# A change to a kernel

A Trainium2 kernel in raw Bass. Each change is traced through the code before it is run; then its result is given, and at the end why.

## The inputs

From the reference program:

~~~python
D_MODEL = 2048
BATCH = 1
SEQ = 128
DEPTH = 1
DEC_BATCH = 1
DEC_SEQ = 256
PAST_LEN = 128
GRID_W = 64
D_MIX = D_MODEL
SSD_WIDTH = D_MIX // 2
SSD_HEAD_DIM = 64
SSD_HEADS = SSD_WIDTH // SSD_HEAD_DIM
SSD_GROUPS = 2
SSD_STATE = 128
SSD_CONV_W = 5
SSD_CHUNK = 128
SSD_CONV_CH = SSD_WIDTH + 2 * SSD_GROUPS * SSD_STATE
RWKV_WIDTH = D_MIX - SSD_WIDTH
RWKV_HEAD_DIM = 64
RWKV_HEADS = RWKV_WIDTH // RWKV_HEAD_DIM
DECAY_LORA = 64
ICLR_LORA = 64
GATE_LORA = 160
N_SSD_IN = 2 * SSD_WIDTH + 2 * SSD_GROUPS * SSD_STATE + 2 * SSD_HEADS
N_RWKV_IN = 3 * RWKV_WIDTH + 2 * DECAY_LORA + ICLR_LORA + GATE_LORA
N_IN = N_SSD_IN + N_RWKV_IN
RWKV_SPLITS = [RWKV_WIDTH, 2 * RWKV_WIDTH, 3 * RWKV_WIDTH, 3 * RWKV_WIDTH + DECAY_LORA,
               3 * RWKV_WIDTH + 2 * DECAY_LORA, 3 * RWKV_WIDTH + 2 * DECAY_LORA + ICLR_LORA]
N_EXPERTS = 16
EC_CAPACITY = 2
EXPERT_FF = 1024
N_MOD = 6
NORM_EPS = 1e-6
GN_EPS = 64e-5
DECAY_SCALE = 0.606531
POS_BASE = 10000.0
~~~

The reference program's inputs, by name, type and shape:

~~~text
x_prompt: float32 [1, 128, 2048]
x_sample: float32 [1, 256, 2048]
state_ssd_fwd: float32 [1, 1, 16, 64, 128]
state_ssd_bwd: float32 [1, 1, 16, 64, 128]
state_rwkv_fwd: float32 [1, 1, 16, 64, 64]
state_rwkv_bwd: float32 [1, 1, 16, 64, 64]
c: float32 [1, 2048]
c_ctx: float32 [2048]
w_ada: float32 [1, 2048, 12288]
b_ada: float32 [1, 12288]
norm_mix_g: float32 [1, 2048]
norm_ffn_g: float32 [1, 2048]
w_in: float32 [1, 2048, 6016]
w_out: float32 [1, 2048, 2048]
ssd_conv_w: float32 [1, 5, 1536]
ssd_conv_b: float32 [1, 1536]
ssd_A_log: float32 [1, 2, 16]
ssd_dt_bias: float32 [1, 2, 16]
ssd_D: float32 [1, 16]
ssd_norm_g: float32 [1, 1024]
rwkv_mu: float32 [1, 3424]
rwkv_w0: float32 [1, 2, 1024]
rwkv_w_up: float32 [1, 2, 64, 1024]
rwkv_a0: float32 [1, 1024]
rwkv_a_up: float32 [1, 64, 1024]
rwkv_g_up: float32 [1, 160, 1024]
rwkv_k_k: float32 [1, 1024]
rwkv_k_a: float32 [1, 1024]
rwkv_r_k: float32 [1, 16, 64]
rwkv_ln_g: float32 [1, 1024]
rwkv_ln_b: float32 [1, 1024]
router_w: float32 [1, 2048, 16]
exp_w_gate: float32 [1, 16, 2048, 1024]
exp_w_up: float32 [1, 16, 2048, 1024]
exp_w_down: float32 [1, 16, 1024, 2048]
final_norm_g: float32 [2048]
~~~

## The kernel

This version passes the check below. Parts that the changes do not touch are left out, as marked.

~~~python
import math
from contextlib import ExitStack
import numpy as np
import concourse.bass as bass
from concourse import mybir
F32 = mybir.dt.float32
F32R = mybir.dt.float32r
ALU = mybir.AluOpType
ACT = mybir.ActivationFunctionType
AX = mybir.AxisListType
P = 128
D = 2048
KC = D // P
LC, LS = 128, 256
T = LC + LS
TILES = T // P
GRID_W = 64
HEADS = 16
HD = 64
PAIRS = HEADS // 2
N_SSD_IN = 2592
N_EXP = 16
FF = 1024
CAPC, CAPS = 2 * LC // N_EXP, 2 * LS // N_EXP
SLOTS = CAPC + CAPS
EPS, GN_EPS = 1e-6, 64e-5
DECAY = 0.606531
Q = 64
NCH = T // Q
COND, CCTX = 96, 112
G_MIX, G_FFN, G_FIN, CONV_W, CONV_B, G_SSD = 128, 144, 160, 176, 236, 248
# ... lines 32 to 34 left out
CONST = {}
def constants():
# ... lines 37 to 49 left out
        before = (s < u) if d == 0 else (s > u)
        after = (s > u) if d == 0 else (s < u)
# ... lines 52 to 67 left out
    for name, n in (("row", LS // GRID_W), ("col", GRID_W)):
        ang = (np.arange(n, dtype=f)[:, None] * freqs[None, :]).astype(f)
        table = np.concatenate([np.sin(ang), np.cos(ang)], -1).astype(f)
        pieces[name] = table.T.reshape(KC // 2, P, n).transpose(1, 0, 2).reshape(P, -1)
    at = 0
# ... lines 73 to 76 left out
def ahead(eng, S, *names):
    for name in names:
        eng.sem_inc(S(name), 1)
class Link:
    def __init__(self, eng, sem, base=0):
        self.eng, self.sem, self.base, self.n = eng, sem, base, 0
    def __call__(self, ins):
        ins.then_inc(self.sem, 1)
        self.n += 1
        self.eng.wait_ge(self.sem, self.base + self.n)
def program(nc, I, O, table, stop="all"):
    ctx = ExitStack()
    sem = {}
    def S(name):
        if name not in sem:
            sem[name] = nc.alloc_semaphore(name)
        return sem[name]
# ... lines 94 to 97 left out
    def sb(stack, name, shape, dt=F32):
        return stack.enter_context(nc.sbuf_tensor(name, shape, dt))
    with ctx:
        ps = [ctx.enter_context(nc.psum_tensor(f"bank{n}", [P, 512], F32)) for n in range(8)]
        cst = sb(ctx, "cst", [P, CONST["row"][0]])
        par = sb(ctx, "par", [P, 352])
        modT = sb(ctx, "modT", [P, 96, 2])
        gain = sb(ctx, "gain", [P, 2, KC, 2])
        xT = sb(ctx, "xT", [P, KC, T])
        def C(name, p0=0, p1=P):
            a, b = CONST[name]
            return cst[p0:p1, a:b]
        env = dict(nc=nc, I=I, O=O, table=table, S=S, sb=sb, ps=ps, cst=cst, par=par, modT=modT, gain=gain, xT=xT, C=C)
        setup(**env)
        if stop == "ada":
            return
        with ExitStack() as mix:
            mixed = sb(mix, "mixed", [P, KC, T])
# ... lines 116 to 122 stand in the diff
                reuse_semaphores()
                rwkv(**env, hT=hT, mixed=mixed, lora=lora)
            reuse_semaphores()
            if stop == "rwkv":
                return
            project_out(**env, mixed=mixed)
        if stop == "mix":
            return
        with ExitStack() as ffn:
# ... lines 132 to 134 left out
            gates = sb(ffn, "gates", [2 * SLOTS, D])
# ... lines 136 to 139 left out
def setup(nc, I, O, table, S, sb, ps, cst, par, modT, gain, xT, C):
    RING, HL = 8, 4
    with ExitStack() as st:
# ... lines 143 to 151 left out
        loaded = [S(f"ada_loaded{n}") for n in range(RING)]
        w_ada = I["w_ada"].rearrange("l (q c p) n -> p (l q) c n", p=P, c=4)
        block = st.enter_context(nc.Block())
        @block.sync
        def _(sp):
            def rows_in(t, r0, src):
                n, m = src.shape
                sp.dma_start(rows[r0:r0 + n, t, 0:m], src).then_inc(S("rows_in"), 16)
            at = CONST["row"][0]
            sp.dma_start(cst[:], table[:, 0:at]).then_inc(S("cst_in"), 16)
            sp.dma_start(grid[:], table[:, at:]).then_inc(S("grid_in"), 16)
# ... lines 163 to 182 left out
            def load(i, n):
                sp.dma_start(raw[:, n], w_ada[:, n % 4, :, bass.ds(i * 1024 + (n // 4) * 512, 512)]).then_inc(loaded[n], 16)
            for n in range(RING):
                load(0, n)
            with sp.Fori(1, 12) as i:
                for n in range(RING):
                    sp.wait_ge(S("ada_lo"), i * RING + n - RING + 1)
# ... lines 190 to 192 left out
        def _(pool):
            pool.sem_inc(S("ada_used"), HL)
            nc.gpsimd.memset(rows[64:96, 2, :], 0.0).then_inc(S("rows_zero"), 1)
        @block.tensor
        def _(pe):
# ... lines 198 to 217 left out
            def body(i, prev):
                for n in range(RING):
                    g, q = n // 4, n % 4
                    pe.wait_ge(S("ada_lo"), i * RING + n + 1)
# ... lines 222 to 235 left out
        def _(act):
            act.wait_ge(S("par_done"), 1)
            nc.scalar.activation(cs[:, 1], par[:, COND:COND + 32].rearrange("p (a k) -> p a k", a=2), ACT.Sigmoid).then_inc(S("cond_sig"), 1)
            def row_out(i, g):
                act.wait_ge(S("ada_used"), i * RING + 4 * g + 4 + HL)
                nc.scalar.copy(arow[:, g], ps[3 + g][0:4, :]).then_inc(S("ada_row"), 1)
            def body(i, prev):
                for n in range(RING):
                    act.wait_ge(loaded[n], (i + 1) * 16)
                    act.wait_ge(S("ada_used"), i * RING + n + 1)
                    nc.scalar.copy(hi[:, n % HL], raw[:, n]).then_inc(S("ada_hi"), 1)
                    if n == 1 and prev:
                        row_out(i - 1, 1)
                    if n == 5:
                        row_out(i, 0)
            body(0, False)
            with act.Fori(1, 12) as i:
                body(i, True)
            row_out(11, 1)
        @block.vector
        def _(dve):
            link = Link(dve, S("setup_dve"))
            dve.wait_ge(S("par_T"), 1)
            nc.vector.tensor_copy(par[:, 0:NPAR], ps[0][:, 0:NPAR]).then_inc(S("par_done"), 1)
# ... lines 260 to 266 left out
            for t in range(TILES):
                for q in range(4):
                    g = 4 * t + q
                    dve.wait_ge(S("xT_in"), g + 1)
                    src = ps[1 + g % 2][:].rearrange("p (k r c) -> p k r c", k=4, r=2)
                    dst = xT[:, 4 * q:4 * q + 4, t * P:(t + 1) * P].rearrange("p k (r c) -> p k r c", r=2)
                    if t == 0:
                        ins = nc.vector.tensor_copy(dst, src)
                    elif q < 2:
                        pos = grid[:, 0:nrow].rearrange("p (k r) -> p k r", r=4)[:, 4 * q:4 * q + 4, 2 * (t - 1):2 * t]
                        ins = nc.vector.tensor_tensor(dst, src, pos.unsqueeze(3).to_broadcast([P, 4, 2, 64]), ALU.add)
                    else:
                        pos = grid[:, nrow:].rearrange("p (k c) -> p k c", c=64)[:, 4 * q - 8:4 * q - 4, :]
                        ins = nc.vector.tensor_tensor(dst, src, pos.unsqueeze(2).to_broadcast([P, 4, 2, 64]), ALU.add)
                    ins.then_inc(S("xT_out"), 1)
            with dve.Fori(0, 12) as i:
                for n in range(RING):
                    dve.wait_ge(S("ada_hi"), i * RING + n + 1)
                    nc.vector.tensor_tensor(lo[:, n % HL], raw[:, n], hi[:, n % HL].bitcast(F32), ALU.subtract).then_inc(S("ada_lo"), 1)
            dve.wait_ge(S("ada_col"), 24)
            link(nc.vector.tensor_tensor(modT[:], ps[5][:, 0:192].rearrange("p (k a) -> p k a", a=2),
                                         par[:, 0:96].unsqueeze(2).to_broadcast([P, 96, 2]), ALU.add))
# ... lines 289 to 331 stand in the diff
        link(nc.vector.scalar_tensor_tensor(acc[:], cin[:, t:t + 388], taps(t), acc[:], ALU.mult, ALU.add))
    nc.vector.scalar_tensor_tensor(acc[:], cin[:, 4:392], taps(4), acc[:], ALU.mult, ALU.add).then_inc(S(tag + "conv"), 1)
def ssd(nc, I, O, table, S, sb, ps, cst, par, modT, gain, xT, C, hT, mixed, lora):
    w_in = I["w_in"].rearrange("l (k p) n -> p (l k) n", p=P)
    with ExitStack() as st:
        B = sb(st, "B", [P, 2, T])
        Cm = sb(st, "Cm", [P, 2, T])
        Btok = sb(st, "Btok", [P, 2, TILES, P])
        BC = sb(st, "BC", [P, 2, TILES, P])
        cum = sb(st, "cum", [HEADS, 2, T])
        ea = sb(st, "ea", [HEADS, 2, T])
        r7 = sb(st, "r7", [HEADS, 7])
        tokq = sb(st, "tokq", [P, 3, 2, TILES, HEADS])
# ... lines 345 to 357 stand in the diff
        reset = sb(st, "reset", [HEADS, 2, T])
# ... lines 359 to 380 stand in the diff
            nc.gpsimd.memset(lp[:], 0.0).then_inc(S("pads_zero"), 1)
        @block.tensor
        def _(pe):
# ... lines 384 to 391 stand in the diff
                if n >= 2:
                    pe.wait_ge(S("bc_in"), n - 1)
                project(1 + n, ps[2 + n % 2][:, 0:T], 0, P, S("bc_proj"))
# ... lines 395 to 398 left out
            for g in range(2):
                pe.wait_ge(S("bc_ready"), 4)
                for t in range(TILES):
                    mm = pe.transpose(ps[6][:, t * P:(t + 1) * P], B[:, g, t * P:(t + 1) * P], C("ident"))
                mm.then_inc(S("btok_in"), 1)
                for t in range(TILES):
# ... lines 405 to 419 stand in the diff
            nc.scalar.activation(q[:, 1], q[:, 1], ACT.Exp, scale=-1.0).then_inc(S("dt_exp"), 1)
            act.wait_ge(S("pads_zero"), 1)
            for n in range(4):
                act.wait_ge(S("bc_proj"), n + 1)
                if n >= 2:
                    act.wait_ge(S("bc_conv"), n - 1)
                nc.scalar.copy(cin[:, n % 2, 2:130], ps[2 + n % 2][:, 0:LC])
                nc.scalar.copy(cin[:, n % 2, 134:390], ps[2 + n % 2][:, LC:T]).then_inc(S("bc_in"), 1)
                act.wait_ge(S("bc_conv"), n + 1)
                nc.scalar.activation(sig[:], acc[:], ACT.Sigmoid, bias=par[:, CONV_B + 8 + n:CONV_B + 9 + n]).then_inc(S("bc_sig"), 1)
            for n in range(4):
                act.wait_ge(S("lora_proj"), n + 1)
                b = ps[4 + n % 2][0:LW[n]]
                nc.scalar.copy(lp[0:LW[n], n, 1:129], b[:, 0:LC])
                nc.scalar.copy(lp[0:LW[n], n, 130:386], b[:, LC:T]).then_inc(S("lora_in"), 1)
            for g in range(2):
                act.wait_ge(S("btok_in"), g + 1)
                nc.scalar.copy(Btok[:, g], ps[6][:, 0:T].rearrange("p (t n) -> p t n", t=TILES)).then_inc(S("btok_out"), 1)
                act.wait_ge(S("bcm_in"), g + 1)
                nc.scalar.copy(BC[:, g], ps[7][:, 0:T].rearrange("p (t n) -> p t n", t=TILES)).then_inc(S("btok_out"), 1)
            act.wait_ge(S("lora_mixed"), 4)
            nc.scalar.activation(lora[:, 0], lora[:, 0], ACT.Tanh)
            nc.scalar.activation(lora[:, 2:4], lora[:, 2:4], ACT.Sigmoid)
            act.wait_ge(S("cum_ready"), 2)
            nc.scalar.activation(ea[:], cum[:], ACT.Exp)
            nc.scalar.activation(r7[:, 0:6], q[:, 0, :, 0:3], ACT.Exp)
# ... lines 446 to 451 stand in the diff
            link(nc.vector.memset(lora[:, 3], 0.0))
            dve.wait_ge(S("A_exp"), 1)
            dve.wait_ge(S("dt_proj"), 2)
            for d in range(2):
                link(nc.vector.tensor_scalar(dt[:, d], ps[d][0:HEADS, 0:T], small[:, 2 + d:3 + d], None, ALU.add))
            nc.vector.scalar_tensor_tensor(q[:, 1], dt[:], -1.0, dt[:], ALU.mult, ALU.max).then_inc(S("dt_abs"), 1)
            dve.wait_ge(S("dt_exp"), 1)
            link(nc.vector.tensor_scalar(q[:, 2], q[:, 1], 2.0, None, ALU.add))
            link(nc.vector.reciprocal(q[:, 2], q[:, 2]))
# ... lines 461 to 481 left out
            for n in range(4):
# ... lines 483 to 488 left out
                nc.vector.scalar_tensor_tensor(out[:, LC:T], acc[:, 132:388], b, sig[:, 132:388], ALU.add, ALU.mult).then_inc(S("bc_ready"), 1)
                dve.wait_ge(S("bc_ready"), n + 1)
            for n in range(4):
                m = par[:, MU + LMU[n]:MU + LMU[n] + 1]
                link(nc.vector.tensor_scalar(mu[:, 0, n:n + 1], m, -1.0, 1.0, ALU.mult, ALU.add))
                link(nc.vector.tensor_scalar(mu[:, 1, n:n + 1], m, 0.5, None, ALU.mult))
            for n in range(4):
# ... lines 496 to 499 left out
                for c0, c1, skip in ((0, LC, 0), (LC, T, 1)):
                    ins = nc.vector.scalar_tensor_tensor(lora[0:r, n, c0:c1], lp[0:r, n, c0 + 1 + skip:c1 + 1 + skip], mu[0:r, 0, n:n + 1],
                                                         lt[0:r, c0 + skip:c1 + skip], ALU.mult, ALU.add)
                ins.then_inc(S("lora_mixed"), 1)
                dve.wait_ge(S("lora_mixed"), n + 1)
# ... lines 505 to 518 stand in the diff
        sel = sb(st, "sel", [HEADS, 2, P])
        selc = sb(st, "selc", [HEADS, P])
        xq = sb(st, "xq", [P, 4, TILES, P])
        M = sb(st, "M", [P, 4, TILES, P])
# ... lines 523 to 529 left out
        block = st.enter_context(nc.Block())
        states = [I["state_ssd_fwd"].rearrange("b l h p n -> (b l h p) n"), I["state_ssd_bwd"].rearrange("b l h p n -> (b l h p) n")]
        finals = [O["ssd_fwd"].rearrange("b l h p n -> (b l h p) n"), O["ssd_bwd"].rearrange("b l h p n -> (b l h p) n")]
        ident16 = C("ident", 0, HEADS)
        @block.gpsimd
        def _(pool):
            ahead(pool, S, "z_proj", "hT_in", "eac_out", "r7_out", "seg_done", "sT_out", "s1_ready", "y_done", "xtok_in", "x_conv", "fin_out", "y_in")
# ... lines 537 to 540 left out
                body(1, c, True)
            body(1, PAIRS - 1, False)
        @block.sync
# ... lines 544 to 552 stand in the diff
                    sp.dma_start(h0[:, d], states[d][bass.ds(c * P + 0, P), :]).then_inc(S("h0_in"), 16)
            def body(g, c, more):
                if more:
                    load_w(c + 1)
                    sp.wait_ge(S("hT_in"), c + 2)
                    sp.sem_inc(S("sp_held_s"), 1)
                    load_h0(c + 1)
                sp.wait_ge(S("fin_ready"), c + 1)
# ... lines 561 to 567 stand in the diff
        @block.tensor
        def _(pe):
            def feed(c, n0, n1):
                for n in range(n0, n1):
# ... lines 572 to 579 stand in the diff
            def body(g, c, more):
                def fed(n0, n1):
                    if more:
                        feed(c + 1, n0, n1)
                pe.wait_ge(S("sel_ready"), c + 1)
                for u in range(4):
                    if u == 2:
                        fed(0, FEED[0])
# ... lines 588 to 591 left out
                    pe.matmul(ps[3 + u % 2][:, 0:T], sel[:, u // 2], cum[:, u % 2], start=True, stop=True).then_inc(S("seg_in"), 1)
# ... lines 593 to 598 left out
                pe.matmul(ps[6][:, 0:7], selc[:], r7[:], start=True, stop=True).then_inc(S("r7_in"), 1)
# ... lines 600 to 616 left out
                fed(FEED[4], FEED[5])
# ... lines 618 to 626 left out
                pe.wait_ge(S("eac_out"), c + 2)
                for d, t, k in ((0, 1, 0), (0, 2, 2), (1, 2, 1), (1, 1, 3)):
                    at = d * LS + (t - 1) * P
# ... lines 630 to 637 stand in the diff
            def body(g, c, more):
                act.wait_ge(S("xtok_in"), c + 1)
                nc.scalar.copy(sel[:], ident16[:, bass.ds(c * 2, 2)].unsqueeze(2).to_broadcast([HEADS, 2, P]))
                nc.scalar.copy(selc[:].rearrange("p (h c) -> p h c", h=2),
                               ident16[:, bass.ds(c * 2, 2)].unsqueeze(2).to_broadcast([HEADS, 2, HD])).then_inc(S("sel_ready"), 1)
                act.wait_ge(S("x_proj"), c + 1)
                act.wait_ge(S("x_conv"), c + 1)
                nc.scalar.copy(cin[:, 0, 2:130], ps[0][:, 0:LC])
                nc.scalar.copy(cin[:, 0, 134:390], ps[0][:, LC:T]).then_inc(S("x_in_conv"), 1)
                act.wait_ge(S("x_conv"), c + 2)
                nc.scalar.activation(sig[:], acc[:], ACT.Sigmoid, bias=par[:, bass.ds(c + CONV_B, 1)]).then_inc(S("x_sig"), 1)
# ... lines 649 to 651 left out
                nc.scalar.copy(z[:, 0], ps[1][:, 0:T]).then_inc(S("z_out"), 1)
# ... lines 653 to 667 left out
        def _(dve):
            def body(g, c, more):
                link = Link(dve, S("ssd_dve"), c * STEPS)
                dve.wait_ge(S("x_in_conv"), c + 1)
# ... lines 672 to 675 left out
                nc.vector.scalar_tensor_tensor(xc[:, LC:T], acc[:, 132:388], b, sig[:, 132:388], ALU.add, ALU.mult).then_inc(S("xc_ready"), 1)
                for u in range(4):
                    dve.wait_ge(S("seg_in"), c * 4 + u + 1)
                    dve.wait_ge(S("y_in"), c + 1)
                    for t in range(TILES):
                        ins = nc.vector.scalar_tensor_tensor(M[:, u, t], ps[3 + u % 2][:, t * P:(t + 1) * P], tokq[:, 1, u % 2, t, bass.ds(c * 2 + u // 2, 1)],
                                                             C(f"neg{u % 2}"), ALU.add, ALU.add)
                    ins.then_inc(S("seg_done"), 1)
                dve.wait_ge(S("xtok_in"), c + 2)
                src = ps[2][:, 0:T].rearrange("p (t h c) -> p t h c", t=TILES, h=2)
                for k in range(4):
                    f = tokq[:, (0, 2)[k // 2], k % 2, :, bass.ds(c * 2, 2)].unsqueeze(3).to_broadcast([P, TILES, 2, HD])
                    ins = nc.vector.tensor_tensor(xq[:, k].rearrange("p t (h c) -> p t h c", h=2), src, f, ALU.mult)
                ins.then_inc(S("xq_ready"), 1)
# ... lines 690 to 693 left out
                for d in range(2):
                    ins = nc.vector.scalar_tensor_tensor(s1[:, d], h0[:, d], r7c[:, 3 * d + (1, 2)[d]:3 * d + (1, 2)[d] + 1], ps[5][:, (2 + d) * P:(3 + d) * P], ALU.mult, ALU.add)
                ins.then_inc(S("s1_ready"), 1)
                for u in range(4):
                    dve.wait_ge(S("M_exp"), c * 4 + u + 1)
                    nc.vector.tensor_tensor(M[:, u], M[:, u], BC[:, bass.ds(g, 1)].rearrange("p a t n -> p (a t) n"), ALU.mult).then_inc(S("M_ready"), 1)
# ... lines 700 to 707 left out
                nc.vector.tensor_tensor(mixed[:, bass.ds(c, 1)].rearrange("p a t -> p (a t)"), y[:], z[:, 1], ALU.mult).then_inc(S("y_done"), 1)
                assert link.n == STEPS
            turns(dve, body)
    with ExitStack() as st:
        sq = sb(st, "sq", [P, 2, T])
        rstd = sb(st, "rstd", [P, 2, T])
        block = st.enter_context(nc.Block())
        @block.scalar
        def _(act):
            for k in range(PAIRS):
                if k >= 2:
                    act.wait_ge(S("gn_sum"), k - 1)
                nc.scalar.activation(sq[:, k % 2], mixed[:, k], ACT.Square).then_inc(S("gn_sq"), 1)
            act.wait_ge(S("gn_mean"), 1)
            nc.scalar.sqrt(rstd[:], rstd[:]).then_inc(S("gn_root"), 1)
        @block.tensor
        def _(pe):
            for k in range(PAIRS):
                pe.wait_ge(S("gn_sq"), k + 1)
                pe.matmul(ps[k // HG][:, 0:T], C("ones"), sq[:, k % 2], start=(k % HG == 0), stop=(k % HG == HG - 1)).then_inc(S("gn_sum"), 1)
        @block.vector
        def _(dve):
            dve.wait_ge(S("gn_sum"), PAIRS)
            for g in range(2):
                ins = nc.vector.tensor_scalar(rstd[:, g], ps[g][:, 0:T], 1.0 / (HG * P), EPS, ALU.mult, ALU.add)
            ins.then_inc(S("gn_mean"), 1)
            dve.wait_ge(S("gn_root"), 1)
            nc.vector.reciprocal(rstd[:], rstd[:]).then_inc(S("gn_rstd"), 1)
            dve.wait_ge(S("gn_rstd"), 1)
            for k in range(PAIRS):
                ins = nc.vector.scalar_tensor_tensor(mixed[:, k], mixed[:, k], par[:, G_SSD + k:G_SSD + k + 1], rstd[:, k // HG], ALU.mult, ALU.mult)
            ins.then_inc(S("gn_done"), 1)
def rwkv(nc, I, O, table, S, sb, ps, cst, par, modT, gain, xT, C, hT, mixed, lora):
    w_in = I["w_in"].rearrange("l (k p) n -> p (l k) n", p=P)
    w_up = I["rwkv_w_up"].rearrange("l d r n -> (l d r) n")
    a_up, g_up = I["rwkv_a_up"][0], I["rwkv_g_up"][0]
    with ExitStack() as st:
# ... lines 745 to 751 left out
        r, k, kk, ka, a, g, rk, bonus, t0, yc, rstd = (sb(st, n, [P, T]) for n in ("r", "k", "kk", "ka", "a", "g", "rk", "bonus", "t0", "yc", "gn_rstd"))
# ... lines 753 to 765 left out
        VS = [sb(st, f"VS_{d}", [P, NCH, 2, HD]) for d in range(2)]
# ... lines 767 to 769 left out
        X, XT, CT = ([x[:, j].rearrange("p (c q) -> p c q", c=NCH) for x in WI] for j in range(3))
        PU = [x[:, 1:3].rearrange("p j q -> p (j q)").rearrange("p (c q) -> p c q", c=NCH) for x in WI]
        w_loaded = [S(f"w_loaded{n}") for n in range(3)]
        block = st.enter_context(nc.Block())
        HP = (slice(0, Q), slice(Q, P))
        SEQ = (((0, 1), (2, 3, 4, 5)), ((1, 0), (5, 4, 3, 2)))
# ... lines 776 to 844 left out
        def _(pool):
            ahead(pool, S, "P1_in0", "P1_in1", "XX_ready0", "XX_ready1")
            nc.gpsimd.memset(raw[:], 0.0)
            nc.gpsimd.memset(v[:], 0.0)
            for d in range(2):
                nc.gpsimd.memset(VS[d][:], 0.0)
            nc.gpsimd.memset(reset[:], 1.0).then_inc(S("reset_ones"), 1)
            pool.wait_ge(S("reset_ones"), 1)
            nc.gpsimd.memset(c6(reset[:])[:, :, 0:1], 0.0)
            i2 = C("i2").unsqueeze(1).to_broadcast([P, NCH, Q])
            for d in range(2):
                nc.gpsimd.tensor_copy(M1[d][:, :, 0], i2)
                ins = nc.gpsimd.tensor_copy(M2[d][:, :, 1], i2)
            ins.then_inc(S("rwkv_fixed"), 1)
            with pool.Fori(0, PAIRS) as p:
                for n in range(1, 6):
                    for d in range(2):
                        pool.wait_ge(S(f"W2_ready{d}"), 3 * p + 3)
                        pool.wait_ge(S(f"P1_in{d}"), 5 * p + n - 1 + 1)
                        pool.wait_ge(S(f"XX_ready{d}"), 8 * p + 1)
                        m = C(("high", "low")[d] + str(n)).unsqueeze(1).to_broadcast([P, NCH, Q])
                        nc.gpsimd.tensor_tensor(CT[d], W2[d][:, :, 2], m, ALU.mult).then_inc(S(f"CT_ready{d}"), 1)
# ... lines 867 to 870 left out
            def feed(p, n0, n1):
                for n in range(n0, n1):
                    j, m = n // KC, n // 8
                    if n % 8 == 0:
                        pe.wait_ge(w_loaded[m % 3], (2 * p + (m // 3 + 5)) * 16)
                    if n % KC == 0 and not (isinstance(p, int) and 3 * p + 6 + j == 0):
                        pe.wait_ge(S("raw_in"), 3 * p + (6 + j))
                    mm = pe.matmul(ps[6][:, 0:T], w[:, m % 3, n % 8], hT[:, n % KC], start=(n % KC == 0), stop=(n % KC == KC - 1))
                    if n % 8 == 7:
                        mm.then_inc(S("w_used"), 1)
# ... lines 881 to 1128 left out
        def _(dve):
# ... lines 1130 to 1196 left out
            def body(p, prev, more):
# ... lines 1198 to 1226 left out
                for n in range(1, 6):
                    for d in range(2):
                        dve.wait_ge(S(f"D_in{d}"), 5 * p + n)
                        dve.wait_ge(S(f"X_ready{d}"), 5 * p + n)
                        ins = V.tensor_tensor(X[d], X[d], c6(ps[3 * d + 1][:, 0:T]), ALU.subtract)
                        if n < 5:
                            V.tensor_tensor(XT[d], XT[d], c6(ps[3 * d + 2][:, 0:T]), ALU.subtract).then_inc(S(f"X_ready{d}"), 1)
                        else:
                            ins.then_inc(S(f"X_final{d}"), 1)
# ... lines 1236 to 1245 left out
                for u in range(8):
                    for d in range(2):
                        h, c0, c1 = u // 4, (0, 4)[u // 2 % 2], (4, NCH)[u // 2 % 2]
                        dve.wait_ge(S(f"XX_in{d}"), 8 * p + u + 1)
                        src = ps[3 * d + (2 + u) % 3][:, 0:(c1 - c0) * P].rearrange("p (c q) -> p c q", q=P)
                        dst = XX[d][:, h, c0:c1]
                        if u % 2 == 0:
                            V.tensor_tensor(dst, src, C(f"x_{d}").unsqueeze(1).to_broadcast([P, c1 - c0, P]), ALU.mult).then_inc(S(f"XX_ready{d}"), 1)
                        else:
                            dve.wait_ge(S(f"XX_ready{d}"), 8 * p + u + 1)
                            V.tensor_tensor(dst, dst, src, ALU.add).then_inc(S(f"XX_ready{d}"), 1)
                dve.wait_ge(S("g_out"), p + 1)
                for n, (rnd, item, d, c, nxt) in enumerate(rounds()):
                    dve.wait_ge(S("state_in"), 10 * p + (4, 8, 10)[rnd])
                    src = ps[rnd % 2][0:Q, item * P:(item + 1) * P].rearrange("p (h v) -> p h v", h=2)
                    dst = (fin[:, d] if nxt is None else VS[d][0:Q, nxt].rearrange("p h v -> p (h v)")).rearrange("p (h v) -> p h v", h=2)
                    V.tensor_tensor(dst, src, wls[:, :, d * NCH + c:d * NCH + c + 1].to_broadcast([Q, 2, HD]), ALU.mult).then_inc(S("state_out"), 1)
# ... lines 1263 to 1273 left out
def project_out(nc, I, O, table, S, sb, ps, cst, par, modT, gain, xT, C, mixed):
    RING = 4
    w_out = I["w_out"].rearrange("l (k p) n -> p (l k) n", p=P)
    with ExitStack() as st:
        w = sb(st, "w_out_ring", [P, RING, KC, P])
        loaded = [S(f"out_loaded{n}") for n in range(RING)]
        block = st.enter_context(nc.Block())
        @block.gpsimd
        def _(pool):
            ahead(pool, S, "out_added")
        @block.sync
        def _(sp):
            def load(i, n):
                sp.dma_start(w[:, n], w_out[:, :, bass.ds(i * (RING * P) + n * P, P)]).then_inc(loaded[n], 16)
            for n in range(RING):
                load(0, n)
            with sp.Fori(1, KC // RING) as i:
                for n in range(RING):
                    sp.wait_ge(S("out_in"), i * RING + (n - RING + 1))
                    load(i, n)
        @block.tensor
        def _(pe):
            with pe.Fori(0, KC // RING) as i:
                for n in range(RING):
                    pe.wait_ge(loaded[n], (i + 1) * 16)
                    pe.wait_ge(S("out_added"), i * RING + 1)
                    for k in range(KC):
                        mm = pe.matmul(ps[n][:, 0:T], w[:, n, k], mixed[:, k], start=(k == 0), stop=(k == KC - 1))
                    mm.then_inc(S("out_in"), 1)
        @block.vector
        def _(dve):
            with dve.Fori(0, KC // RING) as i:
                for n in range(RING):
                    dve.wait_ge(S("out_in"), i * RING + (n + 1))
                    for a, c0, c1 in ((1, 0, LC), (0, LC, T)):
                        x = xT[:, bass.ds(i * RING + n, 1), c0:c1].rearrange("p a t -> p (a t)")
                        gate = modT[:, bass.ds(i * RING + (2 * KC + n), 1), a]
                        ins = nc.vector.scalar_tensor_tensor(x, ps[n][:, c0:c1], gate, x, ALU.mult, ALU.add)
                    ins.then_inc(S("out_added"), 1)
HALVES = ((0, CAPC, 1, 0), (CAPC, SLOTS, 0, 1), (SLOTS, SLOTS + CAPC, 1, 0), (SLOTS + CAPC, 2 * SLOTS, 0, 1))
# ... lines 1314 to 1320 stand in the diff
        ohc = sb(st, "ohc", [P, N_EXP, CAPC], F32R)
        ohs = sb(st, "ohs", [P, 2, N_EXP, CAPS], F32R)
# ... lines 1323 to 1327 left out
        block = st.enter_context(nc.Block())
        @block.sync
        def _(sp):
# ... lines 1331 to 1338 stand in the diff
            for t in range(TILES):
                mm = pe.transpose(ps[1][:, t * N_EXP:(t + 1) * N_EXP], lg[:, t * P:(t + 1) * P], C("ident", 0, N_EXP)[:, 0:N_EXP])
            mm.then_inc(S("logits_T"), 1)
            for g in range(12):
# ... lines 1343 to 1345 left out
                for k in range(4):
                    mm = pe.transpose(ps[4 + g % 2][:, k * P:(k + 1) * P], h2[:, 4 * q + k, t * P:(t + 1) * P], C("ident"))
                mm.then_inc(S("h_T"), 1)
            pe.wait_ge(S("aff"), 1)
            for t in range(TILES):
                mm = pe.transpose(ps[2][0:N_EXP, t * P:(t + 1) * P], aff[:, t], C("ident"))
# ... lines 1352 to 1365 left out
            for k in range(KC):
# ... lines 1367 to 1374 left out
                    for half in (hhi, hlo):
                        mm = pe.matmul(ps[7][:], half[:, 1 + t, k * P:(k + 1) * P], ohs[:, t].rearrange("p e c -> p (e c)"),
                                       start=(t == 0 and half is hhi), stop=(t == 1 and half is hlo))
# ... lines 1378 to 1383 stand in the diff
            nc.scalar.activation(aff[:], aff[:], ACT.Exp).then_inc(S("aff_exp"), 1)
            for g in range(12):
                t, q = g // 4, g % 4
                act.wait_ge(S("h_T"), g + 1)
                nc.scalar.copy(hhi[:, t, q * 512:(q + 1) * 512], ps[4 + g % 2][:]).then_inc(S("h_hi"), 1)
            for q in range(4):
                act.wait_ge(S("gates_in"), q + 1)
                nc.scalar.copy(gates[:, q * 512:(q + 1) * 512], ps[4 + q % 2][0:2 * SLOTS, :]).then_inc(S("gates"), 1)
            for k in range(KC):
                act.wait_ge(S("pick_c"), k + 1)
                nc.scalar.copy(picked[:, k].rearrange("p (e s) -> p e s", s=SLOTS)[:, :, 0:CAPC],
                               ps[6][:, 0:N_EXP * CAPC].rearrange("p (e c) -> p e c", e=N_EXP)).then_inc(S("picked_c"), 1)
# ... lines 1396 to 1401 stand in the diff
            link(V.tensor_reduce(mx[:], lt, AX.X, ALU.max))
            V.tensor_tensor(aff[:], lt, mx[:].unsqueeze(2).to_broadcast([P, TILES, N_EXP]), ALU.subtract).then_inc(S("shift_max"), 1)
            dve.wait_ge(S("aff_exp"), 1)
            link(V.tensor_reduce(mx[:], aff[:], AX.X, ALU.add))
            link(V.reciprocal(mx[:], mx[:]))
            V.tensor_tensor(aff[:], aff[:], mx[:].unsqueeze(2).to_broadcast([P, TILES, N_EXP]), ALU.mult).then_inc(S("aff"), 1)
            for c0, c1, a, _ in HALVES:
                ins = V.tensor_copy(gcol[:, :, c0:c1], modT[:, 5 * KC:6 * KC, a:a + 1].to_broadcast([P, KC, c1 - c0]))
            ins.then_inc(S("gcol"), 1)
# ... lines 1411 to 1429 left out
            for t in range(2):
                ins = V.tensor_tensor(ohs[:, t], rank[:, 1 + t].unsqueeze(2).to_broadcast([P, N_EXP, CAPS]), C("iota").unsqueeze(1).to_broadcast([P, N_EXP, CAPS]), ALU.is_equal)
            ins.then_inc(S("onehot"), 1)
# ... lines 1433 to 1436 left out
def experts(nc, I, O, table, S, sb, ps, cst, par, modT, gain, xT, C, picked, rank, aff, gates):
    RING, HL, NS, R2 = 4, 3, 24, 2 * SLOTS
    DOWN = 16
    w_src = [I[n].rearrange("l e (q c p) n -> p (l e q) c n", p=P, c=4) for n in ("exp_w_gate", "exp_w_up", "exp_w_down")]
    with ExitStack() as st:
# ... lines 1442 to 1444 left out
        xs = sb(st, "xs", [P, KC, R2], F32R)
# ... lines 1446 to 1452 left out
        loaded = [S(f"exp_loaded{n}") for n in range(RING)]
        block = st.enter_context(nc.Block())
# ... lines 1455 to 1476 left out
        def _(sp):
            def body(i):
                for n in parts(i)[3]:
                    t, r = before(i, n)
                    j, e, per, q, c0 = (n // 8, i, 4, n % 4, n % 8 // 4 * 512) if n < DOWN else (2, i - 1, 2, n % 2, (n - DOWN) // 2 * 512)
                    if not (isinstance(i, int) and i == 0 and n < RING):
                        sp.wait_ge(S("exp_lo"), t * NS + (r - RING + 1))
                        sp.sem_inc(S("sp_held"), 1)
                    src = w_src[j][:, bass.ds(e * per + q, 1), :, c0:c0 + 512].rearrange("p a c n -> p (a c) n")
                    sp.dma_start(raw[:, r % RING], src).then_inc(loaded[r % RING], 16)
            turns(sp, body)
        @block.tensor
        def _(pe):
            def slot(i, n):
                t, r = before(i, n)
                pe.wait_ge(S("exp_lo"), t * NS + (r + 1))
                bank, first, last = (n // 4, n % 4 == 0, n % 4 == 3) if n < DOWN else (4 + (n - DOWN) // 2 % 2, n % 2 == 0, n % 2 == 1)
# ... lines 1494 to 1649 left out
        sq = sb(st, "f_sq", [P, 2, T])
        rstd = sb(st, "f_rstd", [P, T])
        ytok = sb(st, "ytok", [P, TILES, D])
        block = st.enter_context(nc.Block())
        @block.scalar
        def _(act):
            for k in range(KC):
                if k >= 2:
                    act.wait_ge(S("f_sum"), k - 1)
                nc.scalar.activation(sq[:, k % 2], xT[:, k], ACT.Square).then_inc(S("f_sq"), 1)
            act.wait_ge(S("f_mean"), 1)
            nc.scalar.sqrt(rstd[:], rstd[:]).then_inc(S("f_root"), 1)
            for g in range(1, 12, 2):
                act.wait_ge(S("f_T"), g + 1)
                nc.scalar.copy(ytok[:, g % 3, (g // 3) * 512:(g // 3 + 1) * 512], ps[1 + g % 4][:]).then_inc(S("f_out1"), 1)
        @block.tensor
        def _(pe):
            for k in range(KC):
                pe.wait_ge(S("f_sq"), k + 1)
                pe.matmul(ps[0][:, 0:T], C("ones"), sq[:, k % 2], start=(k == 0), stop=(k == KC - 1)).then_inc(S("f_sum"), 1)
            for g in range(12):
                t, q = g % 3, g // 3
                pe.wait_ge(S("f_y"), 4 * q + 4)
                if g >= 4:
                    pe.wait_ge(S(f"f_out{g % 2}"), (g - 4) // 2 + 1)
                for k in range(4):
                    mm = pe.transpose(ps[1 + g % 4][:, k * P:(k + 1) * P], xT[:, 4 * q + k, t * P:(t + 1) * P], C("ident"))
                mm.then_inc(S("f_T"), 1)
        @block.vector
        def _(dve):
            dve.wait_ge(S("f_sum"), KC)
            nc.vector.tensor_scalar(rstd[:], ps[0][:, 0:T], 1.0 / D, EPS, ALU.mult, ALU.add).then_inc(S("f_mean"), 1)
            dve.wait_ge(S("f_root"), 1)
            nc.vector.reciprocal(rstd[:], rstd[:]).then_inc(S("f_rstd"), 1)
            dve.wait_ge(S("f_rstd"), 1)
            for k in range(KC):
                nc.vector.scalar_tensor_tensor(xT[:, k], xT[:, k], par[:, G_FIN + k:G_FIN + k + 1], rstd[:], ALU.mult, ALU.mult).then_inc(S("f_y"), 1)
            for g in range(0, 12, 2):
                dve.wait_ge(S("f_T"), g + 1)
                nc.vector.tensor_copy(ytok[:, g % 3, (g // 3) * 512:(g // 3 + 1) * 512], ps[1 + g % 4][:]).then_inc(S("f_out0"), 1)
        @block.sync
        def _(sp):
            for q in range(4):
                n = 3 * q + 3
                sp.wait_ge(S("f_out0"), (n + 1) // 2)
                sp.wait_ge(S("f_out1"), n // 2)
                for t in range(TILES):
                    dst = O["y_prompt"][0] if t == 0 else O["y_sample"][0, (t - 1) * P:t * P, :]
                    sp.dma_start(dst[:, q * 512:(q + 1) * 512], ytok[:, t, q * 512:(q + 1) * 512]).then_inc(S("y_stored"), 16)
            sp.wait_ge(S("y_stored"), 16 * 12)
# ... lines 1700 to 1707 left out
def kernel(**inputs):
# ... lines 1709 to 1711 left out
    table = constants()
    arrays = {"table": table}
    I, O = {}, {}
    for name in INS:
        arrays[name] = np.ascontiguousarray(inputs[name])
        I[name] = nc.dram_tensor(name, arrays[name].shape, F32, kind="ExternalInput").ap()
    for name, shape in OUTS:
        O[name] = nc.dram_tensor("out_" + name, shape, F32, kind="ExternalOutput").ap()
    table_ap = nc.dram_tensor("table", table.shape, F32, kind="ExternalInput").ap()
# ... lines 1721 to 1723 left out
~~~

## The check

Each version is built for the chip and then run in the instruction-level simulator with its race detector on. The run must end, and the outputs must be finite and agree with the reference within bounds. A version can fail by a data race, a semaphore race, a deadlock, NaN or inf, wrong values, a read of memory that it has not written, or a refusal by the build. The simulator fills memory that was never written with NaN and refuses most reads of bytes that still belong to an earlier tile. The race detector takes semaphore waits and drains, with what follows from them, as order. Queue order serves between TensorE's matmuls and transposes, except in the row-tile case below; on another engine it does not order a compute instruction's write after an earlier compute instruction's read, whatever the distance. It also counts as data races, when nothing orders them, two engines on one PSUM bank and 32-partition quadrant, reads included; two matmuls from different row tiles of one tiling mode into one bank and quadrant; and two Pool instructions in which different Q7 cores both read or both write the same 16 partitions, the cores being counted from each operand's start partition. A wait on an engine's compute instruction covers its earlier compute instructions. Most reads of SBUF or PSUM bytes last written under another tensor's name are refused, padding included.

## Change 1, to the kernel above

~~~diff
--- before.py
+++ after.py
@@ -116,7 +116,6 @@
             with ExitStack() as proj:
                 hT = sb(proj, "hT", [P, KC, T])
                 lora = sb(proj, "lora", [P, 4, T])
-                norm(**env, which=0, out=hT)
                 ssd(**env, hT=hT, mixed=mixed, lora=lora)
                 if stop == "ssd":
                     return
@@ -289,43 +288,39 @@
             for which, g in ((0, G_MIX), (1, G_FFN)):
                 scale = modT[:, (3 * which + 1) * KC:(3 * which + 2) * KC, :]
                 link(nc.vector.scalar_tensor_tensor(gain[:, which], scale, 1.0, par[:, g:g + KC].unsqueeze(2).to_broadcast([P, KC, 2]), ALU.add, ALU.mult))
-def norm(nc, I, O, table, S, sb, ps, cst, par, modT, gain, xT, C, which, out):
+def norm(nc, st, S, sb, ps, modT, gain, xT, C, which, out):
     tag = f"norm{which}_"
-    with ExitStack() as st:
-        sq = sb(st, tag + "sq", [P, 2, T])
-        rstd = sb(st, tag + "rstd", [P, T])
-        xs = sb(st, tag + "xs", [P, 2, T])
-        block = st.enter_context(nc.Block())
-        @block.scalar
-        def _(act):
-            for k in range(KC):
-                if k >= 2:
-                    act.wait_ge(S(tag + "sum"), k - 1)
-                nc.scalar.activation(sq[:, k % 2], xT[:, k], ACT.Square).then_inc(S(tag + "sq"), 1)
-            act.wait_ge(S(tag + "mean"), 1)
-            nc.scalar.sqrt(rstd[:], rstd[:]).then_inc(S(tag + "root"), 1)
-            for k in range(KC):
-                act.wait_ge(S(tag + "xs"), k + 1)
-                for a, c0, c1 in ((1, 0, LC), (0, LC, T)):
-                    ins = nc.scalar.activation(out[:, k, c0:c1], xs[:, k % 2, c0:c1], ACT.Identity,
-                                               bias=modT[:, 3 * which * KC + k, a:a + 1], scale=gain[:, which, k, a:a + 1])
-                ins.then_inc(S(tag + "out"), 1)
-        @block.tensor
-        def _(pe):
-            for k in range(KC):
-                pe.wait_ge(S(tag + "sq"), k + 1)
-                pe.matmul(ps[0][:, 0:T], C("ones"), sq[:, k % 2], start=(k == 0), stop=(k == KC - 1)).then_inc(S(tag + "sum"), 1)
-        @block.vector
-        def _(dve):
-            dve.wait_ge(S(tag + "sum"), KC)
-            nc.vector.tensor_scalar(rstd[:], ps[0][:, 0:T], 1.0 / D, EPS, ALU.mult, ALU.add).then_inc(S(tag + "mean"), 1)
-            dve.wait_ge(S(tag + "root"), 1)
-            nc.vector.reciprocal(rstd[:], rstd[:]).then_inc(S(tag + "rstd"), 1)
-            dve.wait_ge(S(tag + "rstd"), 1)
-            for k in range(KC):
-                if k >= 2:
-                    dve.wait_ge(S(tag + "out"), k - 1)
-                nc.vector.tensor_tensor(xs[:, k % 2], xT[:, k], rstd[:], ALU.mult).then_inc(S(tag + "xs"), 1)
+    sq = sb(st, tag + "sq", [P, 2, T])
+    rstd = sb(st, tag + "rstd", [P, T])
+    xs = sb(st, tag + "xs", [P, 2, T])
+    def scalar(act):
+        for k in range(KC):
+            if k >= 2:
+                act.wait_ge(S(tag + "sum"), k - 1)
+            nc.scalar.activation(sq[:, k % 2], xT[:, k], ACT.Square).then_inc(S(tag + "sq"), 1)
+        act.wait_ge(S(tag + "mean"), 1)
+        nc.scalar.sqrt(rstd[:], rstd[:]).then_inc(S(tag + "root"), 1)
+        for k in range(KC):
+            act.wait_ge(S(tag + "xs"), k + 1)
+            for a, c0, c1 in ((1, 0, LC), (0, LC, T)):
+                ins = nc.scalar.activation(out[:, k, c0:c1], xs[:, k % 2, c0:c1], ACT.Identity,
+                                           bias=modT[:, 3 * which * KC + k, a:a + 1], scale=gain[:, which, k, a:a + 1])
+            ins.then_inc(S(tag + "out"), 1)
+    def tensor(pe):
+        for k in range(KC):
+            pe.wait_ge(S(tag + "sq"), k + 1)
+            pe.matmul(ps[0][:, 0:T], C("ones"), sq[:, k % 2], start=(k == 0), stop=(k == KC - 1)).then_inc(S(tag + "sum"), 1)
+    def vector(dve):
+        dve.wait_ge(S(tag + "sum"), KC)
+        nc.vector.tensor_scalar(rstd[:], ps[0][:, 0:T], 1.0 / D, EPS, ALU.mult, ALU.add).then_inc(S(tag + "mean"), 1)
+        dve.wait_ge(S(tag + "root"), 1)
+        nc.vector.reciprocal(rstd[:], rstd[:]).then_inc(S(tag + "rstd"), 1)
+        dve.wait_ge(S(tag + "rstd"), 1)
+        for k in range(KC):
+            if k >= 2:
+                dve.wait_ge(S(tag + "out"), k - 1)
+            nc.vector.tensor_tensor(xs[:, k % 2], xT[:, k], rstd[:], ALU.mult).then_inc(S(tag + "xs"), 1)
+    return scalar, tensor, vector
 def conv_silu(nc, S, tag, eng, link, cin, acc, sig, out, taps, bias):
     link(nc.vector.tensor_scalar(acc[:], cin[:, 0:388], taps(0), None, ALU.mult))
     for t in range(1, 4):
@@ -345,13 +340,15 @@
         cin = sb(st, "cin", [P, 2, 392])
         acc = sb(st, "acc", [P, 388])
         sig = sb(st, "sig", [P, 388])
-        ssd_shared(nc, I, S, sb, ps, par, C, hT, lora, w_in, B, Cm, Btok, BC, cum, ea, r7, tokq, cin, acc, sig)
-        ssd_heads(nc, I, O, S, sb, ps, par, C, hT, mixed, w_in, Cm, Btok, BC, cum, ea, r7, tokq, cin, acc, sig)
-def ssd_shared(nc, I, S, sb, ps, par, C, hT, lora, w_in, B, Cm, Btok, BC, cum, ea, r7, tokq, cin, acc, sig):
+        w_xz = sb(st, "w_xz", [P, 2, KC, P])
+        ssd_shared(nc, I, S, sb, ps, par, modT, gain, xT, C, hT, lora, w_xz, w_in, B, Cm, Btok, BC, cum, ea, r7, tokq, cin, acc, sig)
+        ssd_heads(nc, I, O, S, sb, ps, par, C, hT, mixed, w_xz, w_in, Cm, Btok, BC, cum, ea, r7, tokq, cin, acc, sig)
+def ssd_shared(nc, I, S, sb, ps, par, modT, gain, xT, C, hT, lora, w_xz, w_in, B, Cm, Btok, BC, cum, ea, r7, tokq, cin, acc, sig):
     COLS = [(2560, 32)] + [(2048 + n * P, P) for n in range(4)] + \
            [(N_SSD_IN + 3072, P), (N_SSD_IN + 3200, 64), (N_SSD_IN + 3264, P), (N_SSD_IN + 3392, 32)]
     with ExitStack() as st:
-        w = sb(st, "w_shared", [P, 6, KC, P])
+        RING = 5
+        w = sb(st, "w_shared", [P, RING, KC, P])
         dt = sb(st, "dt", [HEADS, 2, T])
         q = sb(st, "q", [HEADS, 4, 2, T])
         small = sb(st, "small", [HEADS, 6])
@@ -359,22 +356,25 @@
         lp = sb(st, "lp", [P, 4, T + 3])
         lt = sb(st, "lt", [P, T + 1])
         mu = sb(st, "mu_l", [P, 2, 4])
+        norm_scalar, norm_tensor, norm_vector = norm(nc, st, S, sb, ps, modT, gain, xT, C, 0, hT)
         loaded = [S(f"shared_loaded{n}") for n in range(9)]
         block = st.enter_context(nc.Block())
         LW = [P, 64, P, 32]
         LMU = [MU_WD, MU_AD, MU_GD0, MU_GD1]
         @block.sync
         def _(sp):
-            for n, (c0, width) in enumerate(COLS):
-                if n == 6:
-                    sp.wait_ge(S("dt_proj"), 2)
-                if n > 6:
-                    sp.wait_ge(S("bc_proj"), n - 6)
-                sp.dma_start(w[:, n % 6, :, 0:width], w_in[:, :, c0:c0 + width]).then_inc(loaded[n], 16)
             with nc.allow_non_contiguous_dma(reason="per-head scalars"):
                 sp.dma_start(small[:, 0:2], I["ssd_A_log"].rearrange("l d h -> h (l d)")).then_inc(S("small_in"), 16)
                 sp.dma_start(small[:, 2:4], I["ssd_dt_bias"].rearrange("l d h -> h (l d)")).then_inc(S("small_in"), 16)
                 sp.dma_start(r7[:, 6:7], I["ssd_D"].rearrange("l h -> h l")).then_inc(S("small_in"), 16)
+            for n, (c0, width) in enumerate(COLS):
+                if n == RING:
+                    sp.wait_ge(S("dt_proj"), 2)
+                if n > RING:
+                    sp.wait_ge(S("bc_proj"), n - RING)
+                sp.dma_start(w[:, n % RING, :, 0:width], w_in[:, :, c0:c0 + width]).then_inc(loaded[n], 16)
+            for j, name in enumerate("xz"):
+                sp.dma_start(w_xz[:, j], w_in[:, :, 1024 * (1 - j):1024 * (1 - j) + P]).then_inc(S(f"w{name}_loaded"), 16)
         @block.gpsimd
         def _(pool):
             nc.gpsimd.memset(cin[:], 0.0)
@@ -384,8 +384,11 @@
             def project(n, bank, m0, m, done):
                 pe.wait_ge(loaded[n], 16)
                 for k in range(KC):
-                    mm = pe.matmul(bank, w[:, n % 6, k, m0:m0 + m], hT[:, k], start=(k == 0), stop=(k == KC - 1))
+                    if n == 0 and m0 == 0:
+                        pe.wait_ge(S("norm0_out"), k + 1)
+                    mm = pe.matmul(bank, w[:, n % RING, k, m0:m0 + m], hT[:, k], start=(k == 0), stop=(k == KC - 1))
                 mm.then_inc(done, 1)
+            norm_tensor(pe)
             project(0, ps[0][0:HEADS, 0:T], 0, HEADS, S("dt_proj"))
             project(0, ps[1][0:HEADS, 0:T], HEADS, HEADS, S("dt_proj"))
             for n in range(4):
@@ -405,15 +408,22 @@
                     mm = pe.matmul(ps[7][:, t * P:(t + 1) * P], B[:, g, t * P:(t + 1) * P], Cm[:, g, t * P:(t + 1) * P], start=True, stop=True)
                 mm.then_inc(S("bcm_in"), 1)
                 pe.wait_ge(S("btok_out"), 2 * g + 2)
+            pe.wait_ge(S("dt_abs"), 1)
+            for j, name in enumerate("xz"):
+                pe.wait_ge(S(f"w{name}_loaded"), 16)
+                for k in range(KC):
+                    mm = pe.matmul(ps[j][:, 0:T], w_xz[:, j, k], hT[:, k], start=(k == 0), stop=(k == KC - 1))
+                mm.then_inc(S(f"{name}_proj"), 1)
             pe.wait_ge(S("rows_ready"), 1)
             for j, src in enumerate((dt, cum, q[:, 3])):
                 for d in range(2):
                     for t in range(TILES):
                         at = ((j * 2 + d) * TILES + t) * HEADS
-                        mm = pe.transpose(ps[0][:, at:at + HEADS], src[:, d, t * P:(t + 1) * P], C("ident", 0, HEADS)[:, 0:HEADS])
+                        mm = pe.transpose(ps[2][:, at:at + HEADS], src[:, d, t * P:(t + 1) * P], C("ident", 0, HEADS)[:, 0:HEADS])
             mm.then_inc(S("tokq_in"), 1)
         @block.scalar
         def _(act):
+            norm_scalar(act)
             act.wait_ge(S("small_in"), 48)
             nc.scalar.activation(small[:, 4:6], small[:, 0:2], ACT.Exp).then_inc(S("A_exp"), 1)
             act.wait_ge(S("dt_abs"), 1)
@@ -446,6 +456,7 @@
             nc.scalar.activation(q[:, 2], q[:, 2], ACT.Exp).then_inc(S("decay_exp"), 1)
         @block.vector
         def _(dve):
+            norm_vector(dve)
             link = Link(dve, S("shared_dve"))
             link(nc.vector.memset(reset[:], 1.0))
             link(nc.vector.memset(reset[:].rearrange("p d (t c) -> p (d t) c", c=P)[:, :, 0:1], 0.0))
@@ -505,14 +516,13 @@
             dve.wait_ge(S("decay_exp"), 1)
             nc.vector.tensor_tensor(q[:, 3], q[:, 2], dt[:], ALU.mult).then_inc(S("rows_ready"), 1)
             dve.wait_ge(S("tokq_in"), 1)
-            src = ps[0][:, 0:288].rearrange("p (q r) -> p q r", q=3)
+            src = ps[2][:, 0:288].rearrange("p (q r) -> p q r", q=3)
             dst = tokq[:].rearrange("p q d t h -> p q (d t h)")
             link(nc.vector.tensor_copy(dst, src))
             link(nc.vector.tensor_scalar(dst[:, 1], dst[:, 1], -1.0, None, ALU.mult))
-def ssd_heads(nc, I, O, S, sb, ps, par, C, hT, mixed, w_in, Cm, Btok, BC, cum, ea, r7, tokq, cin, acc, sig):
+def ssd_heads(nc, I, O, S, sb, ps, par, C, hT, mixed, w, w_in, Cm, Btok, BC, cum, ea, r7, tokq, cin, acc, sig):
     HG = KC // 4
     with ExitStack() as st:
-        w = sb(st, "w_xz", [P, 2, KC, P])
         h0 = sb(st, "h0", [P, 2, P])
         xc = sb(st, "xc", [P, T])
         z = sb(st, "z", [P, 2, T])
@@ -544,9 +554,8 @@
         def _(sp):
             def load_w(c):
                 for j, name in enumerate("xz"):
-                    if not (isinstance(c, int) and c == 0):
-                        sp.wait_ge(S(name + "_proj"), c + j)
-                        sp.sem_inc(S("sp_held_s"), 1)
+                    sp.wait_ge(S(name + "_proj"), c + j)
+                    sp.sem_inc(S("sp_held_s"), 1)
                     sp.dma_start(w[:, j], w_in[:, :, bass.ds(c * P + 1024 * (1 - j), P)]).then_inc(S(f"w{name}_loaded"), 16)
             def load_h0(c):
                 for d in range(2):
@@ -561,7 +570,6 @@
                 sp.sem_inc(S("sp_held_s"), 1)
                 for d in range(2):
                     sp.dma_start(finals[d][bass.ds(c * P + 0, P), :], fin[:, d]).then_inc(S("fin_out"), 16)
-            load_w(0)
             load_h0(0)
             turns(sp, body)
             sp.wait_ge(S("fin_out"), 16 * 2 * PAIRS + 1)
@@ -572,8 +580,7 @@
                     j, k = n // KC, n % KC
                     if k == 0:
                         pe.wait_ge(S(("wx_loaded", "wz_loaded")[j]), (c + 1) * 16)
-                        if not (isinstance(c, int) and c == 0):
-                            pe.wait_ge(S(("x_in_conv", "z_out")[j]), c)
+                        pe.wait_ge(S(("x_in_conv", "z_out")[j]), c)
                     mm = pe.matmul(ps[j][:, 0:T], w[:, j, k], hT[:, k], start=(k == 0), stop=(k == KC - 1))
                     if k == KC - 1:
                         mm.then_inc(S(("x_proj", "z_proj")[j]), 1)
@@ -630,8 +637,7 @@
                     mm = pe.matmul(ps[7][:, at:at + P], sT[:, k], Cm[:, bass.ds(g, 1), t * P:(t + 1) * P], start=True, stop=True)
                 mm.then_inc(S("yo_in"), 1)
                 fed(FEED[5], 2 * KC)
-            FEED = (12, 16, 22, 26, 28, 30)
-            feed(0, 0, 2 * KC)
+            FEED = (12, 14, 18, 22, 26, 28)
             turns(pe, body)
         @block.scalar
         def _(act):
@@ -1314,7 +1320,7 @@
 def route(nc, I, O, table, S, sb, ps, cst, par, modT, gain, xT, C, picked, rank, aff, gates):
     with ExitStack() as st:
         h2 = sb(st, "h2", [P, KC, T])
-        norm(nc, I, O, table, S, sb, ps, cst, par, modT, gain, xT, C, which=1, out=h2)
+        norm_scalar, norm_tensor, norm_vector = norm(nc, st, S, sb, ps, modT, gain, xT, C, 1, h2)
         rw = sb(st, "rw", [P, KC, N_EXP])
         hhi = sb(st, "hhi", [P, TILES, D], F32R)
         hlo = sb(st, "hlo", [P, TILES, D], F32R)
@@ -1331,8 +1337,10 @@
             sp.dma_start(rw[:], I["router_w"].rearrange("l (k p) n -> p (l k) n", p=P)).then_inc(S("rw_loaded"), 16)
         @block.tensor
         def _(pe):
+            norm_tensor(pe)
             pe.wait_ge(S("rw_loaded"), 16)
             for k in range(KC):
+                pe.wait_ge(S("norm1_out"), k + 1)
                 mm = pe.matmul(ps[0][0:N_EXP, 0:T], rw[:, k], h2[:, k], start=(k == 0), stop=(k == KC - 1))
             mm.then_inc(S("logits_in"), 1)
             pe.wait_ge(S("logits"), 1)
@@ -1378,6 +1386,7 @@
                 mm.then_inc(S("pick_s"), 1)
         @block.scalar
         def _(act):
+            norm_scalar(act)
             act.wait_ge(S("logits_in"), 1)
             nc.scalar.copy(lg[:], ps[0][0:N_EXP, 0:T]).then_inc(S("logits"), 1)
             act.wait_ge(S("shift_max"), 1)
@@ -1396,6 +1405,7 @@
         @block.vector
         def _(dve):
             V = nc.vector
+            norm_vector(dve)
             link = Link(dve, S("route_dve"))
             dve.wait_ge(S("logits_T"), 1)
             lt = ps[1][:, 0:TILES * N_EXP].rearrange("p (t e) -> p t e", t=TILES)
~~~

### Trace

1. Hunks in order.
- program: the separate norm call for `which=0` goes.
- norm: now allocates `sq`, `rstd`, `xs` on the caller's stack and returns three bodies. Bank 0, semaphores `norm{which}_*`.
- ssd: `w_xz` is allocated here and passed to both callees.
- ssd_shared: `w_shared` falls from 6 slots to `RING = 5`. The norm bodies run first on ACT, PE and DVE. The small DMAs move ahead of the weights, and two `w_xz` DMAs are added.
- tensor body: waits on `norm0_out`; the x and z projections of pair 0 go into banks 0 and 1; the tokq transposes move from bank 0 to bank 2, as does DVE's read.
- ssd_heads: first load, first feed and their guards go; `FEED` changes.
- route: the norm bodies run inside its block, with a `norm1_out` wait per k.

2. Arguments. The call `ssd_shared(nc, I, S, sb, ps, par, modT, gain, xT, C, hT, lora, w_xz, w_in, ...)` matches its def. `ssd_heads(... hT, mixed, w_xz, w_in, ...)` matches `mixed, w, w_in`. `norm(nc, st, S, sb, ps, modT, gain, xT, C, 0, hT)` matches too, as does the route call with `1, h2`.

3. Norm inside ssd_shared. ACT squares k=0 and 1, then k=2 waits for `sum` 1, up to k=15 at 14. PE sums into `ps[0]`; DVE waits for 16 and reads the bank, ACT takes the root, DVE the reciprocal. Is hT read before it is written? `pe.wait_ge(S("norm0_out"), k + 1)` runs at n=0, m0=0: values 1, 9 in the middle, 16 last. The increment sits on the second activation of the pair, and a wait on it covers the engine's earlier compute instructions. All later projections follow these waits on PE.

4. Does `project(0, ps[0][0:HEADS, 0:T], ...)` overwrite bank 0 while DVE still reads the sum? It first needs `norm0_out` 1, which needs `norm0_xs` 1, which comes after DVE's `rstd` wait and so after the tensor_scalar that reads bank 0. That closes both the data and the bank conflict. The start flag opens a new group after the norm group has ended.

5. Ring of 5. Loads n=0..4 fill slots 0..4. n=5 reuses slot 0 after `dt_proj` 2, both readers of column set 0. n=6 reuses slot 1 after `bc_proj` 1; n=7 slot 2 after 2; n=8 slot 3 after 3. Project 1+n with n=0,1,2 reads slots 1,2,3, so each wait names the slot's reader. Widths: n=0 wrote only 32 columns of slot 0, but n=5 writes 128 there and is the next reader's source; n=6 writes 64 and n=8 writes 32, matching `LW`.

6. Can SP and PE block each other? PE's norm and dt projections need `loaded[0]` only. The bc loop needs loads 1..4, issued with no wait. The last ring wait is `bc_proj` 3, which PE reaches through `bc_in` 1 from ACT. ACT gets there after norm, `small_in` 48 (now issued first), and `dt_abs`. DVE reaches `dt_abs` after its norm, `A_exp` and `dt_proj`. The `w_xz` loads then need nothing more, so no cycle appears.

7. The x and z projections. Banks 0 and 1 were last read by DVE in the two dt additions. `dt_abs` is signalled by a later DVE instruction after both link waits, and `pe.wait_ge(S("dt_abs"), 1)` precedes the matmuls. Weights: `pe.wait_ge(S(f"w{name}_loaded"), 16)`. Columns: j=0 starts at 1024 and j=1 at 0, the same as `c * P + 1024 * (1 - j)` at c=0.

8. Transposes in bank 2. ACT reads bank 2 for bc n=0 and n=2. Is the n=2 read finished? PE has passed `bc_ready` 4; DVE's fourth output uses `sig` of n=3, from ACT after its bank copies. So ACT's reads of banks 2 and 3 precede. DVE reads after `tokq_in`, and its following link wait completes that before the block ends. Banks 0 and 1 keep x and z untouched meanwhile in the printed lines; lines 395-398 and the other omitted ones are unseen.

9. Semaphores carried into heads. At c=0 ACT waits `x_proj` 1, already met. `z_proj` gets 1 from PE in the shared block and 1 from `ahead`, the same total of 2 as before. SP's `load_w(1)` waits `x_proj` 1 and `z_proj` 2, so pool's increment is needed. Could PE's next z increment meet that wait instead? `feed(1, ...)` needs `wz_loaded` 32, which follows SP's wait. The next x increment needs `wx_loaded` 32 in the same way. No reset stands between the two callees in the printed ssd.

10. Heads weights. The write of `w[:, 0]` for c=1 comes after `x_proj` 1; PE's feed for c=1 waits `x_in_conv` 1 and `z_out` 1, as the old guard gave for c≥1. Since the first feed is gone, c is never 0 in either place. New `FEED`: first segment 0..12, then 14, 18, 22, 26, 28, 32. n=16 stays in the segment FEED[1] to FEED[2], as in the old 16..22, so the `z_out` wait stays in the same segment.

11. Route. `norm_tensor` ends before `logits`, and `norm1_out` k+1 guards each h2 read. Bank 0 is overwritten after DVE's read, as in step 4. Later transposes of h2 follow on PE. `norm_vector` precedes `logits_T`, so DVE waits on nothing PE needs. Lines 1411-1429 are unseen.

12. Space in ssd_shared, bytes per partition. Outer: par 1408, modT 768, gain 256, xT, mixed and hT 73728, lora 6144: 82304. ssd: six of 3072, r7 28, tokq 1152, cin 3136, acc and sig 3104, w_xz 16384: 42236. Shared: w 40960, dt 3072, q 12288, small 24, reset 3072, lp 6192, lt 1540, mu 32, norm 7680: 74860. The sum is 199400. The Trainium skill gives about 208 KiB usable on trn2, leaving about 13,400 for `cst`, about 3,350 columns. Its definition is left out; the printed names (ident, ones, neg, x_d, high and low masks, i2, iota) come to roughly 1500. The total cannot be formed exactly, but nothing printed exceeds it.

13. Weighing. No fault is found in order, values or initialisation. The riskiest access is the x and z matmul into banks 0 and 1 while the dt rows might still be read, closed by `pe.wait_ge(S("dt_abs"), 1)`. The remaining doubt is the unseen `cst` width. The forecast is that the version passes.

Verdict before the run: it passes the check (chance of passing: 83 in 100).

### Result

The version passed the check.

## Why change 1 passed

A near version deadlocked:

~~~text
DeadlockException: Deadlock detected!
simulate(): machine quiescent with 7 timeline(s) still parked — deadlock:
  Core 0: ACT waits for SP, SP waits for PE, PE waits for ACT.
  The program has branches, so an instruction said to be still to come may never run.
  Core 0: ACT is stuck at I-1073 (Activation, kernel.py:428): small_in (Sem138) is 0 and must be >= 48. SP I-689 (DMACopy, kernel.py:375) would add 16, but comes 3 instructions after I-686, where SP is stuck; 2 more instructions would add to it.
[cut]
~~~

From that version to this one:

~~~diff
--- before.py
+++ after.py
@@ -364,4 +364,8 @@
         @block.sync
         def _(sp):
+            with nc.allow_non_contiguous_dma(reason="per-head scalars"):
+                sp.dma_start(small[:, 0:2], I["ssd_A_log"].rearrange("l d h -> h (l d)")).then_inc(S("small_in"), 16)
+                sp.dma_start(small[:, 2:4], I["ssd_dt_bias"].rearrange("l d h -> h (l d)")).then_inc(S("small_in"), 16)
+                sp.dma_start(r7[:, 6:7], I["ssd_D"].rearrange("l h -> h l")).then_inc(S("small_in"), 16)
             for n, (c0, width) in enumerate(COLS):
                 if n == RING:
@@ -372,8 +376,4 @@
             for j, name in enumerate("xz"):
                 sp.dma_start(w_xz[:, j], w_in[:, :, 1024 * (1 - j):1024 * (1 - j) + P]).then_inc(S(f"w{name}_loaded"), 16)
-            with nc.allow_non_contiguous_dma(reason="per-head scalars"):
-                sp.dma_start(small[:, 0:2], I["ssd_A_log"].rearrange("l d h -> h (l d)")).then_inc(S("small_in"), 16)
-                sp.dma_start(small[:, 2:4], I["ssd_dt_bias"].rearrange("l d h -> h (l d)")).then_inc(S("small_in"), 16)
-                sp.dma_start(r7[:, 6:7], I["ssd_D"].rearrange("l h -> h l")).then_inc(S("small_in"), 16)
         @block.gpsimd
         def _(pool):
~~~

The easiest place to break is SP's instruction order in `ssd_shared`. With `RING = 5`, load n=8 waits for `bc_proj` 3. PE's third bc projection first waits for `bc_in` 1, which comes from ACT after `act.wait_ge(S("small_in"), 48)`. So the three per-head loads must not sit behind that wait on SP's queue. In this version they are issued first, and nothing precedes them in the block's SP stream.

The near version issued them last. Its message reads `small_in (Sem138) is 0 and must be >= 48`, with SP stuck at I-686 and the first load, I-689, three instructions later. Two `w_xz` loads stand between, so I-686 is likely load n=8 with its `bc_proj` 3 wait; the message does not name that semaphore. ACT then waits for SP, SP for PE, PE for ACT.

The previous kernel also issued the small loads last. Six slots protected it: n=8 waited only for `bc_proj` 2, and the first two bc projections need no `bc_in`. Shrinking the ring raised that count to 3. The rule comes from the code: an engine's waits hold back what it issues later. The message confirms it.

The trace in hindsight. Step 6 decided it: it names `bc_proj` 3 as the last ring wait, `bc_in` 1 behind it, and `small_in` 48 "now issued first". It did not say that six slots had needed only `bc_proj` 2.

Step 11 is false in "DVE waits on nothing PE needs": `norm_vector` waits for `norm1_out` k-1, which PE also waits for at k+1. No cycle follows, since ACT gives `norm1_out` k-1 after `norm1_xs` k-1, which DVE has already signalled when it waits.

Step 12's 199400 bytes recount correctly. Its `cst` width was a guess from left-out lines, and step 8 rested partly on unseen lines. The pass settles that the space fits and that the simulator met no fault there; a chip run is not run.

To carry over. When a buffer ring shrinks, recompute each reuse wait and check whether the producer of that count depends on a DMA queued later on the same issuing engine.
